# A change to a kernel

A Trainium2 kernel in Tile for eight cores. Each change is traced through the code before it is run; then its result is given, and at the end why.

## The inputs

From the reference program:

~~~python
D_MODEL = 1024
BATCH = 1
SEQ = 256
DEPTH = 2
GRID_W = 64
CTX_LEN = 256
RWKV_HEAD = 64
RWKV_WIDTH = D_MODEL
RWKV_HEADS = RWKV_WIDTH // RWKV_HEAD
LORA_W = 64
LORA_A = 64
LORA_G = 160
GN_EPS = RWKV_HEAD * 1e-5
CONV_CH = D_MODEL
CONV_K = 31
PEER_HEADS = 8
PEER_NKEYS = 128
PEER_EXPERTS = PEER_NKEYS * PEER_NKEYS
PEER_QDIM = 256
PEER_HALF = PEER_QDIM // 2
PEER_TOPK = 16
PEER_CHUNK = 256
N_BRANCH = 2
NORM_EPS = 1e-6
LN_EPS = 1e-5
P_RWKV = 3 * RWKV_WIDTH + 2 * LORA_W + 2 * LORA_A + LORA_G
P_CONV = 2 * CONV_CH
P_GATE = N_BRANCH * D_MODEL
P_IN = P_RWKV + P_CONV + P_GATE
RWKV_SPLITS = (RWKV_WIDTH, 2 * RWKV_WIDTH, 3 * RWKV_WIDTH,
               3 * RWKV_WIDTH + LORA_W, 3 * RWKV_WIDTH + 2 * LORA_W,
               3 * RWKV_WIDTH + 2 * LORA_W + LORA_A, 3 * RWKV_WIDTH + 2 * LORA_W + 2 * LORA_A)
kernel_name = 'hybrid_rwkv7_conformer_peer_flow_block'
~~~

The reference program's inputs, by name, type and shape, before any split over the cores:

~~~text
x: bfloat16 [1, 256, 1024]
c: bfloat16 [1, 1024]
ctx: bfloat16 [1, 256, 1024]
c_ctx: bfloat16 [1024]
ada_w: bfloat16 [2, 1024, 6144]
ada_b: bfloat16 [2, 6144]
norm1_g: bfloat16 [2, 1024]
norm2_g: bfloat16 [2, 1024]
w_in: bfloat16 [2, 1024, 7584]
shift_mu: bfloat16 [2, 2, 3488]
w0: bfloat16 [2, 2, 1024]
w2: bfloat16 [2, 2, 64, 1024]
a0: bfloat16 [2, 2, 1024]
a2: bfloat16 [2, 2, 64, 1024]
g2: bfloat16 [2, 160, 1024]
k_k: bfloat16 [2, 1024]
k_a: bfloat16 [2, 1024]
r_k: bfloat16 [2, 16, 64]
lnx_g: bfloat16 [2, 1024]
lnx_b: bfloat16 [2, 1024]
w_oA: bfloat16 [2, 1024, 1024]
conv_w: bfloat16 [2, 31, 1024]
cnorm_g: bfloat16 [2, 1024]
cnorm_b: bfloat16 [2, 1024]
w_oB: bfloat16 [2, 1024, 1024]
gate_b: bfloat16 [2, 2048]
w_out: bfloat16 [2, 1024, 1024]
w_q: bfloat16 [2, 1024, 2048]
sub_keys: bfloat16 [2, 8, 2, 128, 128]
peer_u: bfloat16 [2, 16384, 1024]
peer_v: bfloat16 [2, 16384, 1024]
final_g: bfloat16 [1024]
~~~

## The kernel

This version passes the check below. Parts that the changes do not touch are left out, as marked.

~~~python
import contextlib
import heapq
import numpy as np
import concourse.bass as bass
import concourse.tile as tile
from concourse import mybir
from concourse.kernels.custom_comms.mesh import (
    tile_mesh_allgather_device,
    tile_mesh_alltoall_device,
)
F = mybir.dt.float32
R = mybir.dt.float32r
B = mybir.dt.bfloat16
H = mybir.dt.float16
U32 = mybir.dt.uint32
AF = mybir.ActivationFunctionType
OP = mybir.AluOpType
AX = mybir.AxisListType
GROUPS = [list(range(8))]
CD2 = float(np.exp(-0.5)) / 2
ALL8 = ("core_a", "core_b", "hbm")
OSC = 1.0 / 16
def input_shard_spec():
    spec = {nm: (None, ALL8) for nm in ("norm1_g", "norm2_g", "cnorm_g", "cnorm_b", "k_k", "k_a", "lnx_g", "lnx_b")}
    spec.update({nm: (None, None, ALL8) for nm in ("x", "ctx", "w0", "a0", "g2", "w_oA", "conv_w", "w_oB", "w_out", "w_q")})
    spec.update(
        {
# ... lines 28 to 32 left out
            "peer_v": (None, ALL8, None),
            "final_g": (ALL8,),
        }
    )
    return spec
class Sched:
    def __init__(self):
        self.q, self.n, self.when, self.waiting = [], 0, {}, {}
    def start(self, gen, t=0.0, done=None):
        self.n += 1
        heapq.heappush(self.q, (t, self.n, gen, done))
    def fire(self, ev, t):
        self.when[ev] = t
        for tw, n, gen, done in self.waiting.pop(ev, []):
            heapq.heappush(self.q, (max(t, tw), n, gen, done))
    def run(self):
        while self.q:
            t, n, gen, done = heapq.heappop(self.q)
            while True:
                try:
                    r = next(gen)
                except StopIteration:
                    if done:
                        self.fire(done, t)
                    break
                if isinstance(r, tuple):
                    kind, arg = r[0], r[1]
                    if kind == "set":
                        self.fire(arg, t)
                    elif kind == "go":
                        self.start(r[2], t + (r[3] if len(r) > 3 else 0.0), arg)
                    elif arg in self.when:
                        t = max(t, self.when[arg])
                    else:
                        self.waiting.setdefault(arg, []).append((t, n, gen, done))
                        break
                    continue
                t += r
                heapq.heappush(self.q, (t, n, gen, done))
                break
        assert not self.waiting, list(self.waiting)
def kernel(tc, ins, outs):
    nc = tc.nc
    out = outs[0]
    V, S, G, T = nc.vector, nc.scalar, nc.gpsimd, nc.tensor
    pid = nc.sync.partition_id()
    st = {"cp": 0}
    def cp(o, i):
        st["cp"] += 1
        if st["cp"] % 3 == 0:
            V.tensor_copy(o, i)
        else:
            S.copy(o, i)
    p128 = np.arange(128)
    uu, tt = p128 // 64, p128 % 64
    same = (uu[:, None] == uu[None, :]).astype(np.float32)
    before = [(tt[:, None] < tt[None, :]) * same, (tt[:, None] > tt[None, :]) * same]
    incl_m = [(tt[:, None] <= tt[None, :]) * same, (tt[:, None] >= tt[None, :]) * same]
    hsel = np.stack([uu == 0, uu == 1], 1).astype(np.float32)
    parts = [
# ... lines 93 to 99 left out
        ("iota16", np.tile(np.arange(16)[None, :], (128, 1))),
        ("iota128", np.tile(p128[None, :], (128, 1))),
# ... lines 102 to 115 left out
    d_tab = nc.inline_tensor(tab, name="pid_table")
    def allgather(dst, src, stream=None):
        tile_mesh_allgather_device(tc, dst, src, "R p f -> S p R f", replica_groups=GROUPS, stream=stream)
    with contextlib.ExitStack() as es:
        cpool = es.enter_context(tc.sbuf_pool(name="const", bufs=1))
# ... lines 121 to 125 left out
        def ps(shape, dt=F):
            return pp.tile(shape, dt, name="ps", tag="ps")
        def A(shape, dt, name, tag=None, bufs=1):
            return ap.tile(shape, dt, name=name, tag=tag or name, bufs=bufs)
        def W(shape, dt, name, bufs=1, tag=None):
            return tp.tile(shape, dt, name=name, tag=tag or name, bufs=bufs)
        def CT(shape, dt, name):
            return cpool.tile(shape, dt, name=name)
        NCOL = cst.shape[1]
# ... lines 135 to 141 left out
        def put(i, name, src, n, eng):
            r0 = fill[i]
            eng.dma_start(out=pk[i][r0 : r0 + n, 0 : src.shape[-1]], in_=src)
            col[name] = (i, r0)
            fill[i] += n
# ... lines 147 to 150 left out
        def bulk(o, i, window=2, after=None):
            ins_ = nc.sync.dma_start(out=o, in_=i)
            if len(hist) >= window:
                tc.add_manual_dep(ins_.ins, hist[-window].ins.name, mybir.DependencyInfo(mybir.DependencyClass.Sync, mybir.DependencyReason.DATA), reason="bulk window")
            if after is not None:
                tc.add_manual_dep(ins_.ins, after.ins.name, mybir.DependencyInfo(mybir.DependencyClass.Sync, mybir.DependencyReason.DATA), reason="bulk start")
            hist.append(ins_)
# ... lines 158 to 161 left out
        for si, nm in enumerate(("ctx", "x")):
            xin = A([128, 2, 128], B, f"xin{si}", tag=f"ub{si}")
            nc.scalar.dma_start(out=xin[:], in_=ins[nm][0, :, :].rearrange("(q p) n -> p q n", p=128))
            xins.append(xin)
        adag = A([128, 4, 8, 128], B, "adag", tag="gsend")
        adat = [adag[:, i] for i in range(4)] + [A([128, 8, 128], B, f"ada{i}", tag=f"ge{i}")[:] for i in range(8)]
        ada = [adat[0:6], adat[6:12]]
        def load_ada(l, g):
            bulk(ada[l][g], ins["ada_w"][l, :, :].rearrange("(k p) n -> p k n", p=128)[:, :, bass.ds(pb + 1024 * g, 128)])
        sm = ins["shift_mu"][:, :, :].rearrange("l j p -> (l j) p")
        load_ada(0, 0)
        load_ada(0, 1)
        put(1, "ada_b", ins["ada_b"][:, :].rearrange("l (g n) -> (l g) n", n=1024)[:, own], 12, nc.sync)
        for nm in ("norm1_g", "norm2_g"):
            put(1, nm, ins[nm][:, :], 2, nc.gpsimd)
        for nm, o_ in (("mu_k", 1024), ("mu_v", 2048), ("mu_r", 0)):
            put(2, nm, sm[:, bass.ds(pb + o_, 128)], 4, nc.sync)
        put(3, "gate", ins["gate_b"][:, :].rearrange("l (g n) -> (l g) n", n=1024)[:, own], 4, nc.sync)
        put(2, "mu_w", sm[:, 3072:3200], 4, nc.gpsimd)
        put(2, "mu_a", sm[:, 3200:3328], 4, nc.gpsimd)
# ... lines 182 to 189 left out
        put(3, "r_k", ins["r_k"][:, :, :].rearrange("l h n -> l (h n)"), 2, nc.gpsimd)
        put(3, "final_g", ins["final_g"][:].rearrange("(o p) -> o p", o=1), 1, nc.gpsimd)
        put(3, "conv", ins["conv_w"][:, :, :].rearrange("l j p -> (l j) p"), 62, nc.gpsimd)
        cpt = CT([128, 64], F, "cpt")
        SH = CT([128, 2, 4, 128], R, "SH")
# ... lines 195 to 198 left out
        G.memset(Sz[:].bitcast(F), 0.0)
        ident_f = cv("ident")
        ident_b = CT([128, 128], B, "ident_b")
        V.tensor_copy(ident_b[:], ident_f)
        ident_r = CT([128, 128], R, "ident_r")
        V.tensor_copy(ident_r[:], ident_f)
        ident_h = CT([128, 128], H, "ident_h")
        V.tensor_copy(ident_h[:], ident_f)
        hsel_r = CT([128, 2], R, "hsel_r")
        V.tensor_copy(hsel_r[:], cv("hsel"))
        ones2_r = CT([128, 2], R, "ones2_r")
        V.tensor_copy(ones2_r[:], cv("ones2"))
        bm = [CT([128, 128], F, f"nb{d}") for d in range(2)]
        for d in range(2):
# ... lines 213 to 220 left out
        def unpack(i):
            pst = ps([128, 128], B)
            T.transpose(pst[:], pk[i][:], ident_b[:])
            pv[i] = CT([128, 128], F, f"pv{i}")
            V.tensor_copy(pv[i][:], pst[:])
        def C(name, k, n=1):
            i, r0 = col[name]
            return pv[i][:, r0 + k : r0 + k + n]
        xo = [A([128, 256], F, f"xo{s}") for s in range(2)]
        for s in range(2):
            pst = ps([128, 2, 128], B)
            for q in range(2):
                T.transpose(pst[:, q, :], xins[s][:, q, :], ident_b[:])
            V.tensor_copy(xo[s][:], pst[:].rearrange("p q t -> p (q t)"))
        unpack(0)
        sc_f = CT([128, 16], F, "sc_f")
        S.activation(sc_f[:], C("c", 0, 16), AF.Tanh, scale=0.5)
        V.scalar_tensor_tensor(out=sc_f[:], in0=sc_f[:], scalar=1.0, in1=C("c", 0, 16), op0=OP.add, op1=OP.mult)
        sc4 = CT([128, 8, 4], H, "sc4")
# ... lines 240 to 243 left out
        V.tensor_tensor(out=sc4[:, :, 2:4], in0=src, in1=hi_f[:], op=OP.subtract)
# ... lines 245 to 268 left out
        def derived():
            for j, nm in enumerate(("mu_r", "mu_k", "mu_v", "mu_w", "mu_a", "mu_g", "mu_h")):
                V.tensor_reduce(out=omu[:, :, j], in_=C(nm, 0, 4).rearrange("p (l j) -> p l j", j=2), axis=AX.X, op=OP.add)
            V.tensor_scalar(out=omu[:], in0=omu[:], scalar1=-1.0, scalar2=1.0, op0=OP.mult, op1=OP.add)
            V.tensor_scalar(out=kah[:, 0, :], in0=C("k_a", 0, 2), scalar1=0.5, scalar2=None, op0=OP.mult)
            V.tensor_scalar(out=kah[:, 1, :], in0=kah[:, 0, :], scalar1=-1.0, scalar2=1.0, op0=OP.mult, op1=OP.add)
            V.tensor_scalar(out=hb[:, 0:8], in0=C("w0", 0, 8), scalar1=0.5, scalar2=None, op0=OP.mult)
        def behind(name):
            return tc.issue_after(marks[name].ins) if name else contextlib.nullcontext()
        def last_trigger():
            return next(i_ for i_ in reversed(tc.nc.cur_bb.bb.instructions) if "Trigger" in type(i_).__name__)
        def rpow(dst, src_, mul, add, n, sfx):
            t_ = W([128, 8], F, "rp" + sfx)
            V.tensor_scalar(out=t_[:, 0:n], in0=src_, scalar1=mul, scalar2=add, op0=OP.mult, op1=OP.add)
            G.tensor_tensor(out=dst, in0=t_[:, 0:n], in1=mhalf[:, 0:n], op=OP.pow)
        def token_stats(srcs, s, nm):
            n = len(srcs)
            pq = ps([128, 2, n, 2])
            for j in range(2):
                for q, t_ in enumerate(srcs):
                    T.matmul(pq[:, j, q, :], t_[:, j * 128 : (j + 1) * 128], ones2_r[:], start=True, stop=True)
            mine = W([128, 2, n], F, f"{nm}m{s}")
            V.tensor_copy(mine[:], pq[:, :, :, 0])
            every = W([128, 8, 2 * n], F, f"{nm}e{s}")
            allgather(every[:], mine[:].rearrange("p j q -> p (j q)"), stream=f"{nm}{s}")
            yield 2.5
            tot = W([128, 2 * n], F, f"{nm}t{s}")
            V.tensor_reduce(out=tot[:], in_=every[:].rearrange("p r f -> p f r"), axis=AX.X, op=OP.add)
            return tot
        def spread(cols, n, nm):
            rb = W([128, n, 2, 128], R, nm, tag=f"k{n}", bufs=4 if n == 1 else 1)
            V.tensor_copy(rb[:], cols.unsqueeze(3).broadcast_to([128, n, 2, 128]))
            pr = ps([128, n, 256])
            for q in range(n):
                for j in range(2):
                    marks[nm] = T.matmul(pr[:, q, j * 128 : (j + 1) * 128], rb[:, q, j, :], ident_r[:], start=True, stop=True)
            return pr
        def norm_mod(l, wch, s):
            sq = W([128, 256], R, f"nsq{s}")
            S.activation(sq[:], xo[s][:], AF.Square)
            tot = yield from token_stats([sq], s, "n")
            rs = W([128, 1, 2], F, f"rs{s}")
            rpow(rs[:, 0, :], tot[:], 1.0 / 1024, 1e-6, 2, f"{s}")
            yield 1.3
            pr = spread(rs[:], 1, f"nrb{l}{wch}{s}")
            tm = W([128, 256], F, f"ntm{s}", tag=f"nsq{s}")
            V.tensor_tensor(out=tm[:], in0=xo[s][:], in1=pr[:, 0, :], op=OP.mult)
            hm = W([128, 256], H, f"nhm{s}")
            marks[f"hm{l}{wch}{s}"] = S.activation(hm[:], tm[:], AF.Identity, bias=mod[:, l, 3 * wch, s : s + 1], scale=modA[:, l, wch, s : s + 1])
            h = A([128, 8, 256], H, f"h{s}")
            allgather(h[:], hm[:], stream=f"h{s}")
            marks[f"n{l}{wch}{s}"] = last_trigger()
            yield ("set", f"n{l}{wch}{s}")
            yield 4.5
            return h
        NW = 1312
# ... lines 325 to 330 left out
        def load_win(l):
            wi = wp.tile([128, 8, NW], B, name="w_in", tag="w_in")
            wsrc = ins["w_in"][l, :, :].rearrange("(k p) n -> p k n", p=128)
            def piece(nm, sofs, n):
                o = wofs[nm]
                bulk(wi[:, :, o : o + n], wsrc[:, :, sofs : sofs + n] if nm == "lora" else wsrc[:, :, bass.ds(pb + sofs, n)], 1 if l else 2, (marks["hm101"] if "hm101" in marks else marks["q01"]) if l else None)
            return wi, [lambda a_=a_: piece(*a_) for a_ in offs]
        def load_lora(l):
            w = {}
            w["w2"] = wp.tile([128, 128], B, name="w2t", tag="w2t", bufs=2)
            nc.sync.dma_start(out=w["w2"][:], in_=ins["w2"][l, :, :, :].rearrange("d k n -> (d k) n"))
            w["a2"] = wp.tile([128, 128], B, name="a2t", tag="a2t", bufs=2)
            nc.sync.dma_start(out=w["a2"][:], in_=ins["a2"][l, :, :, :].rearrange("d k n -> (d k) n"))
            w["g2"] = wp.tile([128, 2, 128], B, name="g2t", tag="g2t", bufs=2)
            nc.sync.dma_start(out=w["g2"][:, 0, :], in_=ins["g2"][l, 0:128, :])
            nc.sync.dma_start(out=w["g2"][0:32, 1, :], in_=ins["g2"][l, 128:160, :])
            return w
        def load_o(l, w):
            for nm in ("w_oB", "w_oA", "w_out"):
                w[nm] = wp.tile([128, 8, 128], B, name=nm, tag=nm)
                bulk(w[nm][:], ins[nm][l, :, :].rearrange("(k p) n -> p k n", p=128))
        def load_q(l, w):
            w["q"] = wp.tile([128, 8, 256], B, name="w_q", tag="w_q")
            bulk(w["q"][:], ins["w_q"][l, :, :].rearrange("(k p) n -> p k n", p=128))
            skr = W([128, 2, 128], B, "skr")
            nc.sync.dma_start(out=skr[:], in_=ins["sub_keys"][l, 0, :, :, :].rearrange("c n d -> n c d"))
            w["sk"] = wp.tile([128, 2, 128], F, name="skT", tag="skT")
            pst = ps([128, 2, 128], B)
            for c in range(2):
                T.transpose(pst[:, c, :], skr[:, c, :], ident_b[:])
            V.tensor_copy(w["sk"][:], pst[:])
        SET1 = {"sig": "ge0", "at": "ge1", "IN": "ge2", "EX": "ge3", "HT": "ge4", "En": "ge5", "BKT": "ge6", "Uc": "ge7", "Xa": "u0", "WT": "u1", "MbT": "u2", "MkT": "u3"}
        def mix(l, s, w, emit, sinit, prevF, prevL):
            sfx = f"{s}"
            tagn = f"{l}{s}"
            wi = w["in"]
            tg = lambda nm: nm + "0" if s == 0 else SET1.get(nm, nm + "1")
            h = yield from norm_mod(l, 0, s)
            def proj(nm, n=128):
                pz = ps([128, 256])
                for k in range(8):
                    T.matmul(pz[0:n, :], wi[:, k, wofs[nm] : wofs[nm] + n], h[:, k, :], start=(k == 0), stop=(k == 7))
                return pz
            def shifted(nm, j, n=128):
                pz = proj(nm, n)
                z = A([128, 256], F, "z" + nm, tag={"g": "zw", "h": "za"}.get(nm, "z" + nm))
                S.activation(z[0:n, :], pz[0:n, :], AF.Copy, scale=omu[0:n, l, j : j + 1])
                mu = "mu_" + nm
                V.scalar_tensor_tensor(out=z[0:n, 1:256], in0=pz[0:n, 0:255], scalar=C(mu, 2 * l)[0:n], in1=z[0:n, 1:256], op0=OP.mult, op1=OP.add)
                V.scalar_tensor_tensor(out=z[0:n, 0:255], in0=pz[0:n, 1:256], scalar=C(mu, 2 * l + 1)[0:n], in1=z[0:n, 0:255], op0=OP.mult, op1=OP.add)
                return z
            if prevF:
                yield ("wait", prevF)
            if emit:
                gts = A([128, 2, 256], F, "gts" + sfx, tag="gq" + sfx)
                tB = A([128, 256], F, "tB" + sfx)
            else:
                gts = tB = None
            zk = shifted("k", 1)
# ... lines 390 to 398 left out
            sqk = W([128, 256], R, "sqk")
            S.activation(sqk[:], zk[:], AF.Square, scale=C("k_k", l))
            pq = ps([128, 2, 2])
            for j in range(2):
                T.matmul(pq[:, j, :], sqk[:, j * 128 : (j + 1) * 128], hsel_r[:], start=True, stop=True)
            t_ = W([128, 4], F, "kn")
            V.tensor_scalar(out=t_[:], in0=pq[:].rearrange("p j h -> p (j h)"), scalar1=1e-24, scalar2=None, op0=OP.max)
            ki = W([128, 4], F, "ki")
            G.tensor_tensor(out=ki[:], in0=t_[:], in1=mhalf[:, 0:4], op=OP.pow)
            if (l, s) == (1, 0):
                yield ("wait", "sum01")
                with tc.issue_after(marks["sum01"].ins):
                    zv = shifted("v", 2)
            else:
                zv = shifted("v", 2)
            vh = A([128, 256], H, "vh")
# ... lines 415 to 418 left out
            for d in range(2):
# ... lines 420 to 423 left out
                T.matmul(pa_[:], w["a2"][r_, :], ta[r_, :], start=True, stop=True)
                S.activation(sig[:, d, :], pw_[:], AF.Tanh, bias=hb[:, 2 * l + d : 2 * l + d + 1], scale=0.5)
                S.activation(at[:, d, :], pa_[:], AF.Tanh, bias=hb[:, 4 + 2 * l + d : 5 + 2 * l + d], scale=0.5)
            kb_ = W([128, 4, 64], R, "exb", tag="k1", bufs=4)
            V.tensor_copy(kb_[:], ki[:].unsqueeze(2).broadcast_to([128, 4, 64]))
# ... lines 429 to 433 left out
            yield 1.5
            S.activation(sig[:], sig[:], AF.Copy, bias=1.0)
            v4 = lambda t2: t2.rearrange("p (u t) -> p u t", t=64)
            b2 = lambda t2: t2.unsqueeze(1).broadcast_to([128, 2, 256])
            IN = A([128, 2, 256], F, "IN", tag=tg("IN"))
            EX = A([128, 2, 256], F, "EX", tag=tg("EX"))
            HT = A([128, 2, 256], F, "HT", tag=tg("HT"))
# ... lines 441 to 450 left out
            etot = A([128, 2, 4], F, "etot", bufs=2)
            S.activation(etot[:, 0, :].unsqueeze(2), tot0, AF.Exp, scale=-CD2)
            S.activation(etot[:, 1, :].unsqueeze(2), tot1, AF.Exp, scale=-CD2)
            yield 1.5
            Ee, Eh = EX, HT
            S.activation(Ee[:], EX[:], AF.Exp, scale=-CD2)
            En = A([128, 2, 256], F, "En", tag=tg("En"))
            S.activation(En[:], IN[:], AF.Exp, scale=CD2)
            S.activation(Eh[:], HT[:], AF.Exp, scale=-CD2)
            Ei = IN
            if emit:
                S.activation(Ei[:], IN[:], AF.Exp, scale=-CD2)
            kd = A([128, 2, 256], F, "kd")
            S.activation(kd[:], at[:], AF.Identity, scale=kah[:, 0, l : l + 1], bias=kah[:, 1, l : l + 1])
            V.tensor_tensor(out=kd[:], in0=kd[:], in1=b2(zk[:]), op=OP.mult)
            S.activation(at[:], at[:], AF.Copy, scale=0.5, bias=0.5)
            bt = A([128, 2, 256], F, "bt")
            V.tensor_tensor(out=bt[:], in0=at[:], in1=b2(kkt[:]), op=OP.mult)
# ... lines 469 to 489 left out
            def bonus():
# ... lines 491 to 494 left out
                sgh = W([128, 2, 256], H, "sgh")
                S.activation(sgh[:, 0, :], zg[:], AF.Tanh, scale=0.5)
                S.activation(sgh[0:32, 1, :], zh[0:32, :], AF.Tanh, scale=0.5)
                V.tensor_scalar(out=sgh[:, 0, :], in0=sgh[:, 0, :], scalar1=1.0, scalar2=None, op0=OP.add)
                V.tensor_scalar(out=sgh[0:32, 1, :], in0=sgh[0:32, 1, :], scalar1=1.0, scalar2=None, op0=OP.add)
# ... lines 500 to 503 left out
                gl = late["gl"] = A([128, 256], F, "gl", tag=tg("gl"))
                S.activation(gl[:], pg[:], AF.Copy, scale=0.5 * OSC)
                skd = W([128, 256], F, "skd", tag="one")
                V.tensor_tensor(out=skd[:], in0=kd[:, 0, :], in1=kd[:, 1, :], op=OP.add)
                sqb = W([128, 256], R, "sqb", tag="sqk")
                V.scalar_tensor_tensor(out=sqb[:], in0=zr[:], scalar=C("r_k", l), in1=skd[:], op0=OP.mult, op1=OP.mult)
                yield 2.0
                pq = ps([128, 2, 2])
                for j in range(2):
                    T.matmul(pq[:, j, :], sqb[:, j * 128 : (j + 1) * 128], hsel_r[:], start=True, stop=True)
                kb_ = W([128, 4, 64], R, "exb", tag="k1", bufs=4)
                V.tensor_copy(kb_[:], pq[:].rearrange("p j h -> p (j h)").unsqueeze(2).broadcast_to([128, 4, 64]))
                pn = ps([128, 256])
                for j in range(2):
# ... lines 518 to 521 left out
            X = A([128, 4, 4, 64], H, "Xa", tag=tg("Xa"))
            pt = ps([128, 4, 128])
            for dp in range(4):
                T.matmul(pt[:, dp, :], rk[dp // 2][:, dp % 2, 0, :], ident_r[:], start=True, stop=True)
            S.copy(X[:, :, 0:2, :].rearrange("p a h k -> p a (h k)"), pt[:])
            Vt = A([128, 2, 128], H, "Vt", tag=tg("Vt"))
            pt = ps([128, 2, 128])
            for p in range(2):
                T.matmul(pt[:, p, :], vh[:, p * 128 : (p + 1) * 128], ident_h[:], start=True, stop=True)
            S.copy(Vt[:], pt[:])
            NT = A([128, 8, 128], H, "NTa", tag=tg("sig"))
            N = A([128, 8, 128], H, "Na", tag=tg("at"))
# ... lines 534 to 538 left out
            for hd in range(2):
                r_ = slice(64 * hd, 64 * hd + 64)
                for d in range(2):
                    un = slice(4 * hd + 2 * d, 4 * hd + 2 * d + 2)
                    nn = 2 if emit else 1
                    p1 = ps([128, 2, 2, 128])
                    p2 = ps([128, 2, 2, 128])
# ... lines 546 to 559 left out
            BKT = A([128, 2, 4, 128], H, "BKT", tag=tg("BKT"))
            BhT, KhT = BKT[:, 0], BKT[:, 1]
            for srcB, dstB in ((bh, BhT), (kh, KhT)):
                pt = ps([128, 4, 128])
                for dp in range(4):
                    T.matmul(pt[:, dp, :], srcB[:, dp // 2, dp % 2, :], ident_h[:], start=True, stop=True)
                S.copy(dstB, pt[:])
            early = (l, s) == (1, 1)
            if emit:
# ... lines 569 to 577 left out
            for it in range(6):
                nx = "b" if it % 2 == 0 else "a"
                if it < 5:
                    NT2 = A([128, 8, 128], H, "NT" + nx, tag=tg("IN" if nx == "b" else "sig"))
                    if it < 4:
                        N2 = A([128, 8, 128], H, "N" + nx, tag=tg("EX" if nx == "b" else "at"))
                    for g4 in range(2):
                        us = slice(4 * g4, 4 * g4 + 4)
# ... lines 586 to 594 left out
                        yield 0.6
                X2 = A([128, 4, 4, 64], H, "X" + nx, tag=tg("En" if nx == "b" else "Xa"))
                for g2 in range(2):
                    pt = ps([128, 2, 4, 64])
# ... lines 599 to 607 left out
                X = X2
                if it < 5:
                    NT = NT2
                    if it < 4:
                        N = N2
            WT = A([128, 4, 128], R, "WT", tag=tg("WT"))
# ... lines 614 to 626 left out
            for stp in range(4):
                for d in range(2):
                    c = stp if d == 0 else 3 - stp
                    p, u2 = c // 2, c % 2
                    dp = 2 * d + p
                    r_ = slice(64 * u2, 64 * u2 + 64)
                    Sin = sinit[d] if stp == 0 else SH[:, d, stp, :]
                    entry[d][c] = Sin
                    p1 = ps([128, 128])
                    T.matmul(p1[:], WT[:, dp, :], Sin, start=True, stop=True)
                    V.scalar_tensor_tensor(out=Uc[r_, dp, :], in0=p1[r_, :], scalar=-1.0, in1=X[r_, dp, 2:4, :].rearrange("p h v -> p (h v)"), op0=OP.mult, op1=OP.subtract)
                    if stp < 3 or s == 0:
                        So = SH[:, d, stp + 1, :] if stp < 3 else Sfin[:, d, :]
                        p2 = ps([128, 128])
                        T.matmul(p2[:], KhT[r_, dp, :], Vt[r_, p, :], start=True, stop=False)
# ... lines 642 to 675 left out
            yield 2.5
            pq = ps([128, 2, 2, 2])
            for q in range(2):
                for j in range(2):
                    T.matmul(pq[:, q, j, :], o_t[:, q, j * 128 : (j + 1) * 128], hsel_r[:], start=True, stop=True)
            ms = W([128, 2, 4], F, "ms")
            V.tensor_scalar(out=ms[:], in0=pq[:].rearrange("p q j h -> p q (j h)"), scalar1=1.0 / 64, scalar2=None, op0=OP.mult)
            vr = W([128, 4], F, "vr")
            V.tensor_tensor(out=vr[:], in0=ms[:, 0, :], in1=ms[:, 0, :], op=OP.mult)
# ... lines 685 to 704 left out
            oall = A([128, 8, 256], H, "oall" + sfx, tag="exa" + sfx)
            allgather(oall[:], mo[:], stream="o" + sfx)
            yield ("set", "L" + tagn)
            yield 5.5
# ... lines 709 to 717 left out
            mall = A([128, 8, 256], H, "mall" + sfx, tag="exb" + sfx)
            allgather(mall[:], mm_[:], stream="o" + sfx)
            yield 5.5
            py = ps([128, 256])
            for k in range(8):
                marks["yo" + tagn] = T.matmul(py[:], w["w_out"][:, k, :], mall[:, k, :], start=(k == 0), stop=(k == 7))
            yield ("set", "yo" + tagn)
            V.scalar_tensor_tensor(out=xo[s][:], in0=py[:], scalar=mod[:, l, 2, s : s + 1], in1=xo[s][:], op0=OP.mult, op1=OP.add)
            yield 1.5
            yield ("set", "mix" + tagn)
        def conv(l, s, w, proj, gts, tB):
            sfx = f"{s}"
            pcg = proj("cg")
            sg_ = W([128, 256], F, "sg_" + sfx)
            S.activation(sg_[:], pcg[:], AF.Tanh, scale=0.5)
            yield 1.0
            pcu = proj("cu")
            ub = A([128, 640], H, "ub", tag=f"ub{s}")
            G.memset(ub[:], 0.0)
            if s == 0:
                c0, taps = 15, [(j, j) for j in range(31)]
            else:
                c0, taps = 192, [(j, 192 + 64 * (j - 15)) for j in range(12, 19)]
            V.scalar_tensor_tensor(out=ub[:, c0 : c0 + 256], in0=sg_[:], scalar=1.0, in1=pcu[:], op0=OP.add, op1=OP.mult)
            yield 1.0
            pconv = pacc.tile([128, 256], F, name="pconv", tag=f"acc{s}")
            for i, (j, o0) in enumerate(taps):
                dg = W([128, 128], B, "dg", bufs=4)
                if i % 3 < 2:
                    S.activation(dg[:], ident_b[:], AF.Copy, scale=cwh[:, 31 * l + j : 31 * l + j + 1])
                else:
                    G.tensor_scalar(out=dg[:], in0=ident_b[:], scalar1=cwh[:, 31 * l + j : 31 * l + j + 1], scalar2=None, op0=OP.mult)
                T.matmul(pconv[:], dg[:], ub[:, o0 : o0 + 256], start=(i == 0), stop=(i == len(taps) - 1))
                if i % 2:
                    yield 0.5
            cst_ = [W([128, 256], R, f"cst{q}{s}") for q in range(2)]
            S.copy(cst_[0][:], pconv[:])
            S.activation(cst_[1][:], pconv[:], AF.Square)
            yield 1.0
            for gi, nm in ((1, "gB"), (0, "gA")):
                pg = proj(nm)
                S.activation(gts[:, gi, :], pg[:], AF.Tanh, bias=hb[:, 8 + 2 * l + gi : 9 + 2 * l + gi], scale=0.5)
                if gi == 1:
                    tot = yield from token_stats(cst_, s, "cn")
            yield ("set", f"gates{l}{s}")
            ms = W([128, 4], F, "ms2" + sfx)
            V.tensor_scalar(out=ms[:], in0=tot[:], scalar1=1.0 / 1024, scalar2=None, op0=OP.mult)
            m3 = ms[:].rearrange("p (j q) -> p q j", q=2)
            vr = W([128, 2], F, "vr2" + sfx)
# ... lines 767 to 773 left out
            if (l, s) == (1, 1):
                yield ("wait", "O11")
            with behind("O11" if (l, s) == (1, 1) else None):
                pr = spread(rm[:], 2, "crb")
            tl = W([128, 256], F, "tl", tag="k1", bufs=4)
            V.tensor_tensor(out=tl[:], in0=cst_[0][:].bitcast(F), in1=pr[:, 0, :], op=OP.mult)
            V.tensor_tensor(out=tl[:], in0=tl[:], in1=pr[:, 1, :], op=OP.subtract)
            th = W([128, 256], F, "th", tag="sg_" + sfx)
            S.activation(th[:], tl[:], AF.Tanh, scale=cnh[:, l : l + 1], bias=cnh[:, 2 + l : 3 + l])
            xx = W([128, 256], F, "xx", tag="k1", bufs=4)
            S.activation(xx[:], tl[:], AF.Identity, scale=C("cnorm_g", l), bias=C("cnorm_b", l))
            cs = W([128, 256], H, "cs" + sfx)
            V.scalar_tensor_tensor(out=cs[:], in0=th[:], scalar=1.0, in1=xx[:], op0=OP.add, op1=OP.mult)
            call = A([128, 8, 256], H, "call", tag="exb" + sfx)
            allgather(call[:], cs[:], stream="c" + sfx)
            yield 5.5
            pyb = ps([128, 256])
# ... lines 791 to 795 left out
        GE = [[f"ge{4 * s_ + i}" for i in range(4)] for s_ in range(2)]
        UT = [nm + "0" for nm in ("sig", "at", "IN", "EX", "HT", "En", "Xa", "WT", "MbT", "MkT", "BKT")] + ["bE", "kE", "bt", "u0", "u1"]
        def turn(l):
            held[f"ut{l}"] = []
            for e in range(16):
# ... lines 801 to 806 left out
                yield 2.0
                pst = ps([128, 8, 128], B)
                for k in range(8):
                    T.transpose(pst[:, k, :], uin[:, k * 128 : (k + 1) * 128], ident_b[:])
                ut = A([128, 8, 128], B, "ut", tag=UT[e])
                (V.tensor_copy if e % 3 == 2 else S.copy)(ut[:], pst[:])
                held[f"ut{l}"].append(ut)
                yield ("set", f"ut{l}_{e}")
                yield 0.5
        HID_GATES = {(0, 0, 0): "gn01", (0, 0, 2): "ya01", (0, 0, 4): "yo01", (0, 1, 6): "rs01"}
        def hidden(l, s):
            h2 = held[f"h2{l}{s}"]
            ge = held[f"ge{l}{s}"] = [A([128, 4, 256], H, "ge", tag=GE[s][i]) for i in range(4)]
            for e2 in range(8):
                yield ("wait", f"ut{l}_{2 * e2 + 1}")
# ... lines 822 to 825 left out
                with behind(gate):
                    for i in range(2):
                        for k in range(8):
                            T.matmul(ph[:, i, :], held[f"ut{l}"][2 * e2 + i][:, k, :], h2[:, k, :], start=(k == 0), stop=(k == 7))
                S.copy(ge[e2 // 2][:, 2 * (e2 % 2) : 2 * (e2 % 2) + 2, :], ph[:])
                yield 2.0
            for q in range(4):
                S.activation(ge[q][:], ge[q][:], AF.Gelu)
        i16 = CT([128, 16, 16], B, "iota16_b")
        def peer(l, s, w, prev):
# ... lines 836 to 853 left out
            for t in range(2):
                scb = A([128, 2, 2, 128], F, "scb", tag=("exa", "exb")[t] + sfx)
                scs, sc2 = [], []
                for c in range(2):
# ... lines 858 to 860 left out
                    sc2.append(scb[:, 1, c, :])
                    S.copy(scs[c], psc[:])
                for op_ in range(5):
                    for c in range(2):
# ... lines 865 to 871 left out
                        elif op_ == 3:
                            V.max(hi, sc2[c])
                        else:
                            V.max_index(idxu[:, t, c, 8:16], hi, sc2[c])
                yield 2.6
# ... lines 877 to 882 left out
            for op_ in range(5):
                for t in range(2):
# ... lines 885 to 891 left out
                    elif op_ == 3:
                        V.max(hi, cand2[t][:])
                    else:
                        V.max_index(posu[:, t, 8:16], hi, cand2[t][:])
            yield 4.5
# ... lines 897 to 905 left out
            V.tensor_scalar(out=ij[:, :, 1], in0=posu[:], scalar1=15, scalar2=None, op0=OP.bitwise_and)
            ijf = W([128, 4, 16], B, "ijf")
            V.tensor_copy(ijf[:], ij[:].rearrange("p t c k -> p (t c) k"))
            idxf = W([128, 4, 16], B, "idxf")
            V.tensor_copy(idxf[:], idxu[:].rearrange("p t c k -> p (t c) k"))
            eq = W([128, 4, 16, 16], B, "eq", tag="k2")
            for f in range(4):
                V.tensor_tensor(out=eq[:, f], in0=ijf[:, f].unsqueeze(2).broadcast_to([128, 16, 16]), in1=i16[:], op=OP.is_equal)
            for f in range(4):
                V.tensor_tensor(out=eq[:, f], in0=eq[:, f], in1=idxf[:, f].unsqueeze(1).broadcast_to([128, 16, 16]), op=OP.mult)
            for wd in (8, 4, 2):
                V.tensor_tensor(out=eq[:, :, :, 0:wd], in0=eq[:, :, :, 0:wd], in1=eq[:, :, :, wd : 2 * wd], op=OP.add)
            V.tensor_tensor(out=rt[:, :, 0:2, :], in0=eq[:, :, :, 0].rearrange("p (t c) k -> p t c k", t=2), in1=eq[:, :, :, 1].rearrange("p (t c) k -> p t c k", t=2), op=OP.add)
            V.reciprocal(sm_[:], sm_[:])
            V.tensor_tensor(out=rt[:, :, 2, :], in0=ex[:], in1=sm_[:].unsqueeze(2).broadcast_to([128, 2, 16]), op=OP.mult)
            rta = A([128, 8, 96], B, "rta", tag="exb" + sfx)
            allgather(rta[:], rt[:].rearrange("p t q k -> p (t q k)"), stream="r" + sfx)
            yield ("set", "top" + tagn)
            yield 9.0
            rsel = A([128, 6, 8, 16], F, "rsel", tag="exa" + sfx)
            V.tensor_copy(rsel[:].rearrange("p f r k -> p r f k"), rta[:].rearrange("p r (f k) -> p r f k", k=16))
            pst = ps([128, 3, 32])
            for qn in range(3):
                for t in range(2):
                    marks["rs" + tagn] = T.matmul(pst[:, qn, :], rsel[:, 3 * t + qn, :, :].rearrange("p r k -> p (r k)"), cpt[:, 32 * t : 32 + 32 * t], start=(t == 0), stop=(t == 1))
            yield ("set", "rs" + tagn)
            kT = A([128, 3, 32], B, "kT" + sfx)
            V.tensor_copy(kT[:], pst[:])
            yield 1.5
            if prev:
                yield ("wait", "G" + prev)
            gs = A([128, 128, 32], B, "gs", tag="gsend")
            for b8 in range(8):
                tk = slice(4 * b8, 4 * b8 + 4)
                bc = lambda q: kT[:, q, tk].unsqueeze(1).broadcast_to([128, 128, 4])
                Ao = W([128, 128, 4], B, "Ao", bufs=2)
                V.tensor_tensor(out=Ao[:], in0=iota_rep[:], in1=bc(0), op=OP.is_equal)
                Bo = W([128, 128, 4], B, "Bo", bufs=2)
                V.tensor_tensor(out=Bo[:], in0=iota_rep[:], in1=bc(1), op=OP.is_equal)
                V.tensor_tensor(out=Bo[:], in0=Bo[:], in1=bc(2), op=OP.mult)
                pg = ps([128, 4, 128])
                for j in range(4):
                    T.matmul(pg[:, j, :], Bo[:, :, j], Ao[:, :, j], start=True, stop=True)
                S.copy(gs[:, :, 4 * b8 : 4 * b8 + 4].rearrange("p i t -> p t i"), pg[:])
                yield 1.2
            gsv = gs[:].rearrange("p (s i) t -> p s (i t)", s=8)
            gr = []
            for q, tg in enumerate(("exa", "exb")):
                gr.append(A([128, 8, 256], B, f"gr{q}{s}", tag=tg + sfx))
                tile_mesh_alltoall_device(tc, gr[q][:], gsv[:, :, 256 * q : 256 * q + 256], replica_groups=GROUPS, stream=f"g{q}{s}")
            yield ("set", "G" + tagn)
            yield 4.0
            yield ("wait", "hid" + tagn)
            ge = [held[f"ge{tagn}"][e // 4][:, e % 4, :] for e in range(16)]
            for e in range(16):
                g4 = ge[e].rearrange("p (r t) -> p r t", r=8)
                V.tensor_tensor(out=g4, in0=g4, in1=gr[e // 8][:].rearrange("p r (i t) -> p r i t", i=8)[:, :, e % 8, :], op=OP.mult)
                if e % 4 == 3:
                    yield 0.9
            if prev:
                yield ("wait", "V" + prev)
            part = A([128, 8, 256], B, "part", tag="exb" + sfx)
            for hf in range(2):
                acc = [pacc.tile([128, 2, 256], F, name=f"acc{i}", tag=f"acc{i}") for i in range(2)]
                gate = {("01", 1): "nrb100", ("00", 0): "rs01"}.get((tagn, hf))
                if gate:
                    yield ("wait", {"nrb100": "n100"}.get(gate, gate))
                for e in range(16):
                    if e % 2 == 0:
                        vw = A([128, 2, 512], B, "vw", tag=("u2", "u3", "vw", "u0", "u1", "MbT0", "MkT0")[(e // 2 + 8 * hf) % 7])
                        bulk(vw[:], ins["peer_v"][l, e * 128 : (e + 2) * 128, hf * 512 : (hf + 1) * 512].rearrange("(a p) n -> p a n", p=128), 5)
                    with behind(gate if e == 0 else None):
                        for i in range(4):
                            T.matmul(acc[i // 2][:, i % 2, :], vw[:, e % 2, i * 128 : (i + 1) * 128], ge[e], start=(e == 0 and i % 2 == 0), stop=(e == 15), skip_group_check=True)
                    yield 0.55
                for i in range(2):
                    with tc.issue_after(marks["hm100"].ins) if hf and tagn == "01" else contextlib.nullcontext():
                        S.copy(part[:, 4 * hf + 2 * i : 4 * hf + 2 * i + 2, :], acc[i][:])
            yield ("set", "V" + tagn)
            recv = A([128, 8, 256], B, "recv", tag="exa" + sfx)
            if tagn == "01":
                yield ("wait", "n100")
            with tc.issue_after(marks["n100"]) if tagn == "01" else contextlib.nullcontext():
                tile_mesh_alltoall_device(tc, recv[:], part[:], replica_groups=GROUPS, stream="g0" + sfx)
            yield 5.0
            py = ps([128, 256])
            for r_ in range(8):
                marks["sum" + tagn] = T.matmul(py[:], ident_b[:], recv[:, r_, :], start=(r_ == 0), stop=(r_ == 7))
            yield ("set", "sum" + tagn)
            V.scalar_tensor_tensor(out=xo[s][:], in0=py[:], scalar=mod[:, l, 5, s : s + 1], in1=xo[s][:], op0=OP.mult, op1=OP.add)
            yield 1.5
        zero = [Sz[:], Sz[:]]
        fin = [Sfin[:, 0, :], Sfin[:, 1, :]]
        sch = Sched()
        ws = [{}, {}]
        unpack(1)
        unpack(2)
        modulation(0, 0, 2)
        derived()
        ws[0]["in"], pieces = load_win(0)
        for p_ in pieces:
            p_()
        ws[0].update(load_lora(0))
        for g in range(2, 6):
            load_ada(0, g)
        nc.sync.dma_start(out=cpt[:], in_=d_tab[bass.ds(pid, 1), :, :].rearrange("o p f -> (o p) f"))
        load_o(0, ws[0])
        for g in range(6):
            load_ada(1, g)
        def stream(s):
            yield from mix(0, s, ws[0], True, fin if s else zero, "bon00" if s else None, "L00" if s else None)
            yield from peer(0, s, ws[0], "00" if s else None)
            yield ("wait", "win1")
            if s == 0:
                yield ("wait", "hid01")
            yield from mix(1, s, ws[1], s == 1, fin if s else zero, "M10" if s else "bon01", "L10" if s else "L01")
            if s == 0:
                return
            yield from peer(1, s, ws[1], None)
            yield ("set", "end")
        def rest():
            yield ("wait", "M00")
            guard = contextlib.ExitStack()
            for i_ in marks["M00"]:
                guard.enter_context(tc.issue_after(i_))
            with guard:
                late_setup()
            yield 2.0
            load_q(0, ws[0])
        def late_setup():
            unpack(3)
            V.tensor_scalar(out=hb[:, 8:12], in0=C("gate", 0, 4), scalar1=0.5, scalar2=None, op0=OP.mult)
            V.tensor_scalar(out=cnh[:], in0=C("cnorm_g", 0, 4), scalar1=0.5, scalar2=None, op0=OP.mult)
            V.tensor_scalar(out=cwh[:], in0=C("conv", 0, 62), scalar1=0.5, scalar2=None, op0=OP.mult)
            V.tensor_copy(i16[:], cv("iota16").unsqueeze(1).broadcast_to([128, 16, 16]))
            V.tensor_copy(iota_rep[:], cv("iota128").unsqueeze(2).broadcast_to([128, 128, 4]))
            modulation(0, 2, 6)
            modulation(1, 0, 6)
        def loads():
            yield ("wait", "gates01")
            yield ("wait", "h201")
            ws[1]["in"], pieces = load_win(1)
            for p_ in pieces[0:3]:
                p_()
                yield 2.0
            ws[1].update(load_lora(1))
            yield ("set", "win1")
            yield ("wait", "n101")
            for p_ in pieces[3:]:
                p_()
            load_o(1, ws[1])
            load_q(1, ws[1])
        def turns():
            yield ("wait", "O00")
            yield ("go", "turn0", turn(0))
            yield ("wait", "turn0")
            yield ("wait", "hid01")
            yield ("wait", "L10")
            yield ("go", "turn1", turn(1))
        sch.start(turns(), 0.0)
        sch.start(stream(0), 0.0)
        sch.start(stream(1), 4.0)
        sch.start(rest(), 0.0)
        sch.start(loads(), 0.0)
        sch.run()
        sq = W([128, 256], R, "nsq1")
        S.activation(sq[:], xo[1][:], AF.Square)
        fx = W([128, 256], F, "fx", tag="nsq0")
        V.tensor_scalar(out=fx[:], in0=xo[1][:], scalar1=C("final_g", 0), scalar2=None, op0=OP.mult)
        gen = token_stats([sq], 1, "n")
        try:
            while True:
                next(gen)
        except StopIteration as e_:
            tot = e_.value
        rs = W([128, 2], F, "rs1")
        rpow(rs[:], tot[:], 1.0 / 1024, 1e-6, 2, "1")
        pst = ps([128, 2, 128])
        for q in range(2):
            T.transpose(pst[:, q, :], fx[:, q * 128 : (q + 1) * 128], ident_f)
        fo = W([128, 2, 128], B, "nhm1")
        S.activation(fo[:, 0, :], pst[:, 0, :], AF.Copy, scale=rs[:, 0:1])
        V.tensor_scalar(out=fo[:, 1, :], in0=pst[:, 1, :], scalar1=rs[:, 1:2], scalar2=None, op0=OP.mult)
        fall = A([128, 8, 2, 128], B, "fall", tag="h1")
        allgather(fall[:].rearrange("p r q c -> p r (q c)"), fo[:].rearrange("p q c -> p (q c)"), stream="h1")
        for q in range(2):
            (nc.sync if q else nc.scalar).dma_start(out=out[0, q * 128 : (q + 1) * 128, :].rearrange("p (r c) -> p r c", c=128), in_=fall[:, :, q, :])
~~~

## The check

Each version is built for the chip and then run in the instruction-level simulator with its race detector on. The run must end, and the outputs must be finite and agree with the reference within bounds. A version can fail by a data race, a semaphore race, a deadlock, NaN or inf, wrong values, a read of memory that it has not written, or a refusal by the build. The simulator fills memory that was never written with NaN and refuses most reads of bytes that still belong to an earlier tile. Tile gives a tile its slot at its first write; tiles of one tag take their slots in the order in which the code first writes them, while other ready work may be reordered; a deadlock over slots is found when the kernel is built.

## Change 1, to the kernel above

~~~diff
--- before.py
+++ after.py
@@ -1068,25 +1068,29 @@
         sch.start(rest(), 0.0)
         sch.start(loads(), 0.0)
         sch.run()
+        fx = W([128, 256], F, "fx", tag="nsq0")
+        V.tensor_scalar(out=fx[:], in0=xo[1][:], scalar1=C("final_g", 0), scalar2=None, op0=OP.mult)
         sq = W([128, 256], R, "nsq1")
         S.activation(sq[:], xo[1][:], AF.Square)
-        fx = W([128, 256], F, "fx", tag="nsq0")
-        V.tensor_scalar(out=fx[:], in0=xo[1][:], scalar1=C("final_g", 0), scalar2=None, op0=OP.mult)
-        gen = token_stats([sq], 1, "n")
-        try:
-            while True:
-                next(gen)
-        except StopIteration as e_:
-            tot = e_.value
+        pst = ps([128, 2, 128])
+        pq = ps([128, 2, 2])
+        for q in range(2):
+            T.transpose(pst[:, q, :], fx[:, q * 128 : (q + 1) * 128], ident_f)
+            T.matmul(pq[:, q, :], sq[:, q * 128 : (q + 1) * 128], ones2_r[:], start=True, stop=True)
+        fo = W([128, 2, 130], B, "fo", tag="cst01")
+        S.copy(fo[:, 0, 0:128], pst[:, 0, :])
+        V.tensor_copy(fo[:, 1, 0:128], pst[:, 1, :])
+        V.tensor_copy(fo[:, :, 128:130].bitcast(F), pq[:, :, 0:1])
+        fall = A([128, 8, 2, 130], B, "fall", tag="gsend")
+        allgather(fall[:].rearrange("p r q c -> p r (q c)"), fo[:].rearrange("p q c -> p (q c)"), stream="h1")
+        tot = W([128, 2], F, "nt1")
+        V.tensor_reduce(out=tot[:], in_=fall[:, :, :, 128:130].bitcast(F).rearrange("p r q o -> p (q o) r"), axis=AX.X, op=OP.add)
         rs = W([128, 2], F, "rs1")
         rpow(rs[:], tot[:], 1.0 / 1024, 1e-6, 2, "1")
-        pst = ps([128, 2, 128])
         for q in range(2):
-            T.transpose(pst[:, q, :], fx[:, q * 128 : (q + 1) * 128], ident_f)
-        fo = W([128, 2, 128], B, "nhm1")
-        S.activation(fo[:, 0, :], pst[:, 0, :], AF.Copy, scale=rs[:, 0:1])
-        V.tensor_scalar(out=fo[:, 1, :], in0=pst[:, 1, :], scalar1=rs[:, 1:2], scalar2=None, op0=OP.mult)
-        fall = A([128, 8, 2, 128], B, "fall", tag="h1")
-        allgather(fall[:].rearrange("p r q c -> p r (q c)"), fo[:].rearrange("p q c -> p (q c)"), stream="h1")
-        for q in range(2):
-            (nc.sync if q else nc.scalar).dma_start(out=out[0, q * 128 : (q + 1) * 128, :].rearrange("p (r c) -> p r c", c=128), in_=fall[:, :, q, :])
+            fin_ = A([128, 8, 128], B, "fin", tag=f"ge{q}")
+            if q:
+                V.tensor_scalar(out=fin_[:], in0=fall[:, :, q, 0:128], scalar1=rs[:, q : q + 1], scalar2=None, op0=OP.mult)
+            else:
+                S.activation(fin_[:], fall[:, :, q, 0:128], AF.Copy, scale=rs[:, q : q + 1])
+            (nc.sync if q else nc.scalar).dma_start(out=out[0, q * 128 : (q + 1) * 128, :], in_=fin_[:].rearrange("p r c -> p (r c)"))
~~~

### Trace

1. The diff, in order.
 - `fx` (tag `nsq0`) is now written before `sq` (tag `nsq1`).
 - The `token_stats` generator, with its gather on stream `n1`, is removed.
 - `pst` and a new `pq` are taken from PSUM tag `ps`. The transposes and the ones-matmuls alternate.
 - `fo` becomes [128,2,130] bf16 on tag `cst01`. Columns 0:128 hold data and 128:130 hold one fp32 through a bitcast.
 - `fall` becomes [128,8,2,130] bf16 on tag `gsend`. Its gather stays on stream `h1`.
 - `tot` (`nt1`) is reduced from `fall`; `rs` (`rs1`) follows through `rpow`.
 - `fin_` [128,8,128] bf16 on tags `ge0` and `ge1` takes the scaled result, and two DMAs store it.

2. `fx` and `sq`. Both read `xo[1]`, last written by the `V.scalar_tensor_tensor(out=xo[s][:] ...` of `peer(1, 1, ...)`, traced before `sch.run()` returns. The tags differ and neither tile feeds the other, so the swap alters no value. Earlier holders of `nsq0` and `nsq1` are `sq` and `tm` of `norm_mod`, whose last readers are traced earlier.

3. PSUM. `pst` is 2*128*4 = 1024 bytes and `pq` is 2*2*4 = 16 bytes, each padded to a bank. Does `start=True` at q=1 harm q=0? For q=0 the PE writes pst[:,0,:], then pq[:,0,:]; for q=1, pst[:,1,:], then pq[:,1,:]. The Trainium skill's PSUM page says that `first_mm` clears bits, not data, and each group here is one matmul, so nothing is accumulated over a cleared bit. The two tiles are in different banks. `S.copy` and `V.tensor_copy` both read the bank of `pst`. Simultaneous reads by two engines collide, but two engines touching one bank of one tensor are serialized by the bank tracker. The removed code also read `pst` from both engines.

4. Operands. `fx` and `ident_f` are both fp32, and the transpose output is fp32. `sq` and `ones2_r` are both float32r, as in `token_stats`. Outputs go to PSUM only. The copies read PSUM on ScalarE and VectorE and write SBUF.

5. Meaning of the sum. `pq[:, q, c]` sums 128 local channels of squares for token 128q+p. `pst[:, q, c]` is channel c of the same token, so the partition is the token in both. Summing over r gives 1024 channels, which matches `1.0 / 1024`.

6. Layout of `fo`. The rows are 130 bf16 = 260 bytes, and a partition is 520 bytes. The fp32 values sit at bytes 256 and 516, both multiples of 4. The bitcast view is [128,2,1] with step 65 words, and `pq[:, :, 0:1]` is [128,2,1]. Writes cover 0:128 of each q (S for q=0, V for q=1) and 128:130 of both. All 520 bytes are therefore written before the gather.

7. Slot `cst01`. Its earlier user is `cst_[0]` of `conv(l, 1, ...)`, 256*4 = 1024 bytes, so 520 fits. Its last reader is the `tl` product, traced long before.

8. Slot `gsend`. `fall` needs 8*2*130*2 = 4160 bytes; `gs` has 128*32*2 = 8192. Can a peer write `fall` while this core still sends `gs` of `peer(1,1)`? The two `tile_mesh_alltoall_device` calls read `gs`, and Tile makes the new tile in that slot depend on the release of `gs`, which depends on all accessors. The collective has ready signals for which its peers wait. Their inner form is not printed. This core's chain also runs through `recv` and `xo` before `fx` exists.

9. The gather. Source [128,260] and destination [128,8,260] fit "R p f -> S p R f". The partition row is contiguous on both sides. Stream `h1` earlier carried 512-byte rows and now carries 520. Streams in the printed code always carry one size each, so a size-bound stream would be a hazard. The function's body is not printed and the Trainium skill does not say, so no failure can be derived.

10. Does moving fp32 halves as bf16 change them? Both tiles are bf16, so no cast is asked of the DMA and the bytes pass as they are. Some low halves, read as bf16, have all-ones exponents (about 1 pattern in 256). Thus the transfer can carry what a bf16 view would call NaN. No arithmetic reads columns 128:130 as bf16: the scaling reads `fall[:, :, q, 0:128]`, and the reduce reads the fp32 view. Only a monitor that inspects DMA payloads by dtype would trip. Memory is described as filled with NaN to expose unwritten bytes, so such a monitor is conceivable; this stays a real uncertainty.

11. The reduce. `fall[:, :, :, 128:130].bitcast(F)` is [128,8,2,1] with word steps 130, 65 and 1. After "p r q o -> p (q o) r" it is [128,2,8] with steps 65 and 130. Merging q with o is sound in addresses because o has count 1; q=0 gives words 64, 194, ..., 974 and q=1 gives 129, ..., 1039. The last word ends at byte 4160, the end of the tile. The output `tot` is [128,2] fp32, so it is not a low-precision accumulation. Tag `nt1` had the same shape.

12. `rpow(rs[:], tot[:], ..., 2, "1")`: `t_[:, 0:2]` is [128,2], as before, and GpSimd touches SBUF only. The removed gather's wait is replaced by the dependency of `tot` on `fall`.

13. `fin_`. 8*128*2 = 2048 bytes, equal to a `ge` tile (4*256*2). Who held `ge0` and `ge1`? `mix(1, 1, ...)` took them as `sig`/`at` and `NT`/`N` through `SET1`; the layer-1 `ge` for s=1 is on ge4 to ge7. Those readers precede the end. For q=0 ScalarE scales by `rs[:, 0:1]`; for q=1 VectorE scales by `rs[:, 1:2]`. Input [128,8,128] with row step 260 matches the output shape.

14. Output. Row p of half q receives 8*128 = 1024 channels in order r, c, matching the old "p (r c)" placement. `fin_` is bf16, as the old `fall` was, so there is no cast on the HWDGE queues.

15. Rounding. `fx` is rounded to bf16 before the scaling and once more after it, where there was one rounding at the end. Each is about 2^-9 relative, and ordinary bounds for a bf16 output absorb this. Scaling by `rs` commutes with `final_g`, so the values agree.

16. Weighing. No unwritten byte, slot overlap or unordered pair was found. The riskiest new access is the fp32 sum carried inside the bf16 `fo` and `fall`. It is closed arithmetically by `fall[:, :, :, 128:130].bitcast(F)`, while the reads as bf16 stop at `0:128`. What remains is a finite check on the transfer's bf16 view, ranked first among possible failures, then a size-bound stream. The forecast is a pass, with moderate confidence.

Verdict before the run: it passes the check (chance of passing: 60 in 100).

### Result

The version produced NaN or inf.

~~~text
concourse.bass_interp.WorkerFailure: Worker process crashed during simulation: 1 (exit code 1), 3 (exit code 1), 4 (exit code 1), 5 (exit code 1), 6 (exit code 1), 7 (exit code 1), 8 (exit code 1)
Worker 1 raised bass_rust.NonfiniteError: fo_5923 has 1 nan elements, 0.0030048076923076925%
(The other workers' errors are in this exception's `raised`, and on stderr.)
~~~

## Trying a fix

Step 10 found it. The 0.0030048 percent is one element in 33280, exactly the 128*2*130 of `fo`: a half of a fp32 sum in columns 128:130 reads as NaN in bf16. The repair must carry the sum as real bf16 values, a head and a remainder.

~~~diff
--- before.py
+++ after.py
@@ -1081,9 +1081,12 @@
         S.copy(fo[:, 0, 0:128], pst[:, 0, :])
         V.tensor_copy(fo[:, 1, 0:128], pst[:, 1, :])
-        V.tensor_copy(fo[:, :, 128:130].bitcast(F), pq[:, :, 0:1])
+        V.tensor_copy(fo[:, :, 128:129], pq[:, :, 0:1])
+        V.tensor_tensor(out=fo[:, :, 129:130], in0=pq[:, :, 0:1], in1=fo[:, :, 128:129], op=OP.subtract)
         fall = A([128, 8, 2, 130], B, "fall", tag="gsend")
         allgather(fall[:].rearrange("p r q c -> p r (q c)"), fo[:].rearrange("p q c -> p (q c)"), stream="h1")
         tot = W([128, 2], F, "nt1")
-        V.tensor_reduce(out=tot[:], in_=fall[:, :, :, 128:130].bitcast(F).rearrange("p r q o -> p (q o) r"), axis=AX.X, op=OP.add)
+        every = W([128, 8, 2], F, "ne1")
+        V.tensor_tensor(out=every[:], in0=fall[:, :, :, 128], in1=fall[:, :, :, 129], op=OP.add)
+        V.tensor_reduce(out=tot[:], in_=every[:].rearrange("p r q -> p q r"), axis=AX.X, op=OP.add)
         rs = W([128, 2], F, "rs1")
         rpow(rs[:], tot[:], 1.0 / 1024, 1e-6, 2, "1")
~~~

Both columns now hold finite bf16 numbers, and head plus remainder keeps the sum to about 2^-17 relative, far inside bf16 output rounding. `every` reuses tag `ne1` at its `token_stats` size, so no space is added; only `pq` is read from PSUM in the subtract. The mixed fp32 and bf16 operands are a small risk. The 520-byte rows on stream `h1` and a race hidden by the early stop weigh more. Chance of passing: 85 in 100.

The patched version passed the check.

The run confirms that with two real bf16 values per sum nothing trips the finite check, that the tolerance holds, and that the 520 bytes per partition on `h1` pass; the patched version was not run on a chip. The patch removes the bad bf16 patterns themselves and leaves no test out. It gives up the exact fp32 sum for a rounded remainder, and adds a subtract, an add and the tile `every`. The single gather of change 1 stays. The try says that the repair "must" carry the sum as real bf16 values, which is too strong: sending the sums in fp32 tiles of their own, as the version before the change does, also keeps their halves out of a bf16 tile, at the price of a second gather.

## Why change 1 failed

The message counts `fo` as 33280 bf16 elements, so the tile was tested for finiteness as it was read, through a bf16 view without a bitcast; the test goes by the dtype of the view that reads, and the patched run, which changes only how the sums are carried, agrees with it. A finite fp32 sum cannot have a high half that reads as a bf16 NaN, so the bad element is a low half, which is mantissa bits. The message names the tile but not the instruction; the copy reads only `pq` and writes `fo` through an fp32 view, so it was the gather's bf16 read of `fo[:]` that tripped the check.

Before the change the sums travelled in the fp32 tiles `mine` and `every` of `token_stats`, and the old `fo` held nothing but bf16 results.

On a chip the gather copies bytes without a cast and nothing computes on columns 128:130 as bf16, so only the checker objects.

The trace in hindsight. Step 10 reached the place and let it go: it calls a dtype monitor "conceivable" and limits it to DMA payloads. It also never multiplied its own rate. `pq[:, :, 0:1]` gives 128*2 = 256 sums per core and 2048 over eight cores, so about eight bad patterns were to be expected somewhere. The `B` in `fo` and the plain `fo[:]` handed to `allgather` show that these bytes are seen as bf16, and the check demands no NaN or inf. Step 16 ranked this first, yet called the access "closed arithmetically".

The slot counts of steps 7, 8, 11 and 13 hold. Step 9's worry about a size-bound stream is not borne out: the patched version sends the same number of bytes on `h1` and passes.

To carry over. When fp32 bits are packed into a bf16 tile through a bitcast, count how many low halves read as NaN or inf under the dtype of each view through which they are read, since this checker tests that dtype. Splitting the value into a bf16 head and a bf16 remainder keeps both elements finite at the price of a small rounding.
